# A change to a kernel

A Trainium2 kernel in Tile. Each change is traced through the code before it is run; then its result is given, and at the end why.

## The inputs

From the reference program:

~~~python
D_MODEL = 1024
BATCH = 1
SEQ = 512
DEPTH = 2
GLA_HEADS = 4
GLA_DK = 64
GLA_DV = 128
GLA_RANK = 16
GLA_TAU = 16.0
GLA_CHUNK = 64
DIFF_HEADS = 4
DIFF_DH = 64
DIFF_DV = 2 * DIFF_DH
Q_BLOCK = 128
REL_BUCKETS = 32
REL_MAX_DIST = 128
N_GROUPS = 4
EXPERTS_PER_GROUP = 8
N_EXPERTS = N_GROUPS * EXPERTS_PER_GROUP
TOP_K = 2
D_EXPERT = D_MODEL // 2
RMS_EPS = 1e-6
GLA_QK_W = GLA_HEADS * GLA_DK
GLA_V_W = GLA_HEADS * GLA_DV
DIFF_QK_W = DIFF_HEADS * 2 * DIFF_DH
DIFF_V_W = DIFF_HEADS * DIFF_DV
IN_SPLITS = (GLA_QK_W, GLA_QK_W, GLA_V_W, GLA_V_W, GLA_RANK, GLA_RANK,
             DIFF_QK_W, DIFF_QK_W, DIFF_V_W, D_MODEL, D_MODEL)
D_IN = GLA_QK_W * 2 + GLA_V_W * 2 + GLA_RANK * 2 + DIFF_QK_W * 2 + DIFF_V_W + D_MODEL * 2
kernel_name = 'hybrid_gla_diffattn_hmoe_encoder'
_drawn_inputs = setup_inputs
def setup_inputs(seed: int = 0) -> dict:
    key = jax.random.key(seed)
    ks = jax.random.split(key, 26)
    nrm = lambda k, shape, s: jax.random.normal(k, shape, jnp.float32) * s
    gain = lambda k, shape: 1.0 + 0.05 * jax.random.normal(k, shape, jnp.float32)
    D = D_MODEL
    return {
        'x': nrm(ks[0], (BATCH, SEQ, D), 1.0),
        'c': nrm(ks[1], (BATCH, D), 1.0),
        'w_ada': nrm(ks[2], (DEPTH, D, 6 * D), 0.5 * D ** -0.5),
        'b_ada': nrm(ks[3], (DEPTH, 6 * D), 0.01),
        'norm1_g': gain(ks[4], (DEPTH, D)),
        'norm2_g': gain(ks[5], (DEPTH, D)),
        'w_in': nrm(ks[6], (DEPTH, D, D_IN), D ** -0.5),
        'gla_w_up': nrm(ks[7], (DEPTH, 2, GLA_RANK, GLA_QK_W), GLA_RANK ** -0.5),
        'gla_b_up': nrm(ks[8], (DEPTH, 2, GLA_QK_W), 0.1),
        'gla_norm_g': gain(ks[9], (DEPTH, GLA_DV)),
        'diff_qnorm_g': gain(ks[10], (DEPTH, DIFF_DH)),
        'diff_knorm_g': gain(ks[11], (DEPTH, DIFF_DH)),
        'diff_lambda': nrm(ks[12], (DEPTH, 4, DIFF_DH), 0.1),
        'diff_subnorm_g': gain(ks[13], (DEPTH, DIFF_DV)),
        'rel_bias': nrm(ks[14], (REL_BUCKETS, DIFF_HEADS), 0.5),
        'w_branch_a': nrm(ks[15], (DEPTH, GLA_V_W, D), GLA_V_W ** -0.5),
        'w_branch_b': nrm(ks[16], (DEPTH, DIFF_V_W, D), DIFF_V_W ** -0.5),
        'w_out': nrm(ks[17], (DEPTH, D, D), D ** -0.5),
        'w_router_group': nrm(ks[18], (DEPTH, D, N_GROUPS), D ** -0.5),
        'b_router_group': nrm(ks[19], (DEPTH, N_GROUPS), 0.01),
        'w_router_expert': nrm(ks[20], (DEPTH, D, N_EXPERTS), D ** -0.5),
        'b_router_expert': nrm(ks[21], (DEPTH, N_EXPERTS), 0.01),
        'w_expert_in': nrm(ks[22], (DEPTH, N_EXPERTS, D, 2 * D_EXPERT), D ** -0.5),
        'w_expert_out': nrm(ks[23], (DEPTH, N_EXPERTS, D_EXPERT, D), D_EXPERT ** -0.5),
    }
def setup_inputs(seed=0):
    import zlib
    import numpy as np
    out = dict(_drawn_inputs(seed))
    spreads = {}
    factors = {'b_ada': 3.212,
     'gla_b_up': 5.709,
     'gla_norm_g': 4.387,
     'diff_qnorm_g': 8.0,
     'diff_knorm_g': 8.0,
     'diff_lambda': 5.984,
     'diff_subnorm_g': 4.096,
     'rel_bias': 2.711,
     'b_router_group': 8.0,
     'b_router_expert': 6.913}
    for name, (base, spread) in spreads.items():
        noise = np.random.default_rng([zlib.crc32(name.encode()), seed]).standard_normal(out[name].shape)
        drawn = base * np.exp(spread * noise) if base else spread * noise
        out[name] = __import__('jax').numpy.asarray(drawn.astype(out[name].dtype))
    for name, factor in factors.items():
        out[name] = (out[name] * factor).astype(out[name].dtype)
    return out
~~~

## The kernel

This version passes the check below. Parts that the changes do not touch are left out, as marked.

~~~python
import math
from contextlib import ExitStack
import concourse.bass as bass
import concourse.tile as tile
from concourse import mybir
from concourse.bass import ds
F32 = mybir.dt.float32
F32R = mybir.dt.float32r
BF16 = mybir.dt.bfloat16
I32 = mybir.dt.int32
U8 = mybir.dt.uint8
AF = mybir.ActivationFunctionType
ALU = mybir.AluOpType
AX = mybir.AxisListType
PSUM = bass.MemoryType.PSUM
DRAM = bass.MemoryType.DRAM
P = 128
D = 1024
S = 512
NT = S // P
KT = D // P
H = 4
NE = 32
CAP = 64
NSP = 16
NFIX = 4
GROUPS = [[[(0, 64), (1, 64)], [(2, 64), (3, 64)]],
          [[(6, 64), (7, 64)], [(8, 64), (9, 64)]],
          [[(10, 64), (11, 64)], [(22, 32), (23, 32), (24, 32), (25, 32)]],
          [[(4, 96), (26, 32)], [(5, 96), (27, 32)]],
          [[(12, 64), (13, 64)], [(14, 64), (15, 64)]],
          [[(16, 64), (17, 64)], [(18, 64), (19, 64)]],
          [[(28, 32), (29, 32), (30, 32), (31, 32)], [(20, 64), (21, 64)]]]
WIDE, MEDIUM, SMALL = 4, 6, 22
PLACES = [r for g in GROUPS for p in g for r, _ in p]
FIRST = [sum(len(p) for g in GROUPS[:i] for p in g) for i in range(len(GROUPS))]
MOST = max(sum(len(p) for p in g) for g in GROUPS)
EPS = 1e-6
BUCKETS = [(-511, 15), (-90, 14), (-63, 13), (-45, 12), (-31, 11), (-22, 10), (-15, 9), (-11, 8),
           (-7, 7), (-6, 6), (-5, 5), (-4, 4), (-3, 3), (-2, 2), (-1, 1), (0, 0),
           (1, 17), (2, 18), (3, 19), (4, 20), (5, 21), (6, 22), (7, 23), (8, 24),
           (12, 25), (16, 26), (23, 27), (32, 28), (46, 29), (64, 30), (91, 31), (512, None)]
SPAN = 1024
def build(tc, x_in, c_in, w_ada, b_ada, norm1_g, norm2_g, w_in, gla_w_up, gla_b_up, gla_norm_g,
          diff_qnorm_g, diff_knorm_g, diff_lambda, diff_subnorm_g, rel_bias,
          w_branch_a, w_branch_b, w_out, w_rg, b_rg, w_re, b_re, w1, w2, out, depth=2, dbg=None):
    nc = tc.nc
    top = ExitStack()
    def pool(name, side=None, space=None, bufs=1):
        kw = dict(name=name, bufs=bufs, reuse_waits="tile")
        if side:
            kw["side"] = side
        if space is not None:
            kw["space"] = space
        return tc.tile_pool(**kw)
    cp = top.enter_context(pool("cp"))
    pp = top.enter_context(pool("pp"))
    wp = top.enter_context(pool("wp"))
# ... lines 59 to 65 stand in the diff
        return ps_s.tile([P, 512], F32, tag="s", name=name, bufs=4)
    def const(shape, dt, name):
        return cp.tile(shape, dt, name=name, tag=name)
    ident = const([P, P], F32, "ident")
    nc.gpsimd.memset(ident, 0.0)
    nc.gpsimd.affine_select(ident, ident, pattern=[[-1, P]], compare_op=ALU.not_equal, fill=1.0,
                            base=0, channel_multiplier=1)
    ones = const([P, P], F32, "ones")
    nc.gpsimd.memset(ones, 1.0)
    tri = const([P, 4, P], F32, "tri")
    nc.gpsimd.memset(tri, 1.0 / 16.0)
    def block_diag(t):
        nc.gpsimd.affine_select(t[:, 0:64], t[:, 0:64], pattern=[[0, 64]], compare_op=ALU.is_gt, fill=0.0,
                                base=64, channel_multiplier=-1)
        nc.gpsimd.affine_select(t[:, 64:128], t[:, 64:128], pattern=[[0, 64]], compare_op=ALU.is_ge, fill=0.0,
                                base=-64, channel_multiplier=1)
    for k, (step, chan, op) in enumerate([(1, -1, ALU.is_ge), (-1, 1, ALU.is_ge),
                                          (-1, 1, ALU.is_gt), (1, -1, ALU.is_gt)]):
        nc.gpsimd.affine_select(tri[:, k, :], tri[:, k, :], pattern=[[step, P]], compare_op=op, fill=0.0,
                                base=0, channel_multiplier=chan)
        block_diag(tri[:, k, :])
    chunk_of = const([P, 2], F32, "chunk_of")
    nc.gpsimd.memset(chunk_of, 1.0 / 16.0)
    nc.gpsimd.affine_select(chunk_of[:, 0:1], chunk_of[:, 0:1], pattern=[[0, 1]], compare_op=ALU.is_gt, fill=0.0,
                            base=64, channel_multiplier=-1)
    nc.gpsimd.affine_select(chunk_of[:, 1:2], chunk_of[:, 1:2], pattern=[[0, 1]], compare_op=ALU.is_ge, fill=0.0,
                            base=-64, channel_multiplier=1)
    mask_f = const([P, P], U8, "mask_f")
    mask_b = const([P, P], U8, "mask_b")
    nc.vector.tensor_scalar(mask_f, tri[:, 0, :], 0.0, None, op0=ALU.is_gt)
    nc.vector.tensor_scalar(mask_b, tri[:, 2, :], 0.0, None, op0=ALU.is_gt)
    before = const([P, P], BF16, "before")
    ones_h = const([P, P], BF16, "ones_h")
    nc.gpsimd.memset(ones_h, 1.0)
    nc.gpsimd.memset(before, 1.0)
    nc.gpsimd.affine_select(before, before, pattern=[[1, P]], compare_op=ALU.is_gt, fill=0.0,
                            base=0, channel_multiplier=-1)
    ip_cm = pool("ip")
    ip = ip_cm.__enter__()
    def iota(shape, name, pattern, base=0, chan=0):
        ti = ip.tile([P, 512], I32, tag="iota_i", name=f"{name}_i", bufs=2)
        n = 1
        for v in shape:
            n *= v
        nc.gpsimd.iota(ti[:, :n], pattern=pattern, base=base, channel_multiplier=chan)
        t = const([P, n], F32, name)
        nc.vector.tensor_copy(t, ti[:, :n])
        return t
    slot_no = iota([97], "slot_no", [[1, 97]])
    tok_id = iota([NT], "tok_id", [[-P, NT]], base=S, chan=-1)
    down8 = iota([8], "down8", [[-1, 8]], base=8)
    exp_no = slot_no[:, 0:NE]
    slot_1 = slot_no[:, 1:97]
    caps = iota([8], "caps", [[CAP, 8]], base=CAP)
# ... lines 120 to 123 left out
    place = const([P, NE], F32, "place")
    i0 = 0
    while i0 < NE:
# ... lines 127 to 129 left out
        nc.vector.tensor_copy(place[:, i0:i1], exp_no[:, PLACES[i0]:PLACES[i0] + i1 - i0])
# ... lines 131 to 134 left out
    def bias_table(bp):
# ... lines 136 to 139 left out
        for half in range(2):
            F = wp.tile([P, H, 512], F32, tag="w", name=f"F{half}", bufs=NW)
            o = 512 * half - 511
            for (lo, b), (hi, _) in zip(BUCKETS[:-1], BUCKETS[1:]):
# ... lines 144 to 157 left out
    rows = ap0.tile([P, P], F32, name="rows")
    nc.sync.dma_start(rows[0:8, :], c_in.rearrange("o (k p) -> (o k) p", p=P))
    nc.sync.dma_start(rows[8:24, :], norm1_g.rearrange("l (k p) -> (l k) p", p=P))
    for l_ in range(2):
        nc.sync.dma_start(rows[24 + 32 * l_:56 + 32 * l_, :], b_ada[l_:l_ + 1, 0:4 * D].rearrange("o (k p) -> (o k) p", p=P))
    x = xp.tile([P, NT, D], F32, name="x0", tag="x")
# ... lines 164 to 167 left out
    nc.tensor.transpose(p_[:, 0:88], rows[0:88, :], ident[0:88, 0:88])
# ... lines 169 to 179 left out
    def load_w(src, name):
        t = wp.tile([P, 2048], F32, tag="w", name=name, bufs=NW)
        v = t.rearrange("p (k c) -> p k c", k=src.shape[1])
        nc.sync.dma_start(v, src)
        return v
    def ada_cols(l, j, tp, name):
        t = pp.tile([P, KT], F32, tag=name, name=name, bufs=1)
        v = tp.tile([P, D], F32, tag="bias", name=f"{name}_r", bufs=2)[0:KT, 0:P]
# ... lines 188 to 192 left out
    rows_d = dr.tile([6, 1, D], F32, name="rows_d")
    def ada_ahead(l, j, ap, slot):
        acc = ap.tile([P, D], F32, tag="acc", name=f"acc{l}_{j}", bufs=2)
        for q in range(4):
            w = slot(f"wada{l}_{j}{q}").rearrange("p a n -> p (a n)").rearrange("p (k n) -> p k n", k=2)
            nc.sync.dma_start(w, w_ada[l, q * 256:(q + 1) * 256, j * D:(j + 1) * D].rearrange("(k p) n -> p k n", p=P))
# ... lines 199 to 214 left out
    def ada_row(l, j, name, rp, tp):
        t = rp.tile([P, D], F32, tag=name, name=f"{name}{l}", bufs=1)
        nc.sync.dma_start(t, rows_d[j].broadcast_to([P, D]))
        b = tp.tile([P, D], F32, tag="bias", name=f"b_{name}{l}", bufs=2)
        nc.sync.dma_start(b, b_ada[l:l + 1, j * D:(j + 1) * D].broadcast_to([P, D]))
        nc.vector.tensor_tensor(t, t, b, op=ALU.add)
        return t
# ... lines 222 to 248 left out
    def low_part(lo, src, hi, spare=None):
        flip[0] += 1
        if flip[0] % 4 == 0 if spare is None else spare:
            nc.gpsimd.tensor_tensor(lo, src, hi.bitcast(F32), op=ALU.subtract)
        else:
            nc.vector.tensor_tensor(lo, src, hi.bitcast(F32), op=ALU.subtract)
# ... lines 255 to 258 left out
    def project(src, act, name, sp, natural, evac, ready=(), spare=0):
        nk = src.shape[0] // P
        banks = [mm_bank(f"{name}_b{j}") for j in range(4)]
        for q in range(nk // 4):
            w = ready[q] if q < len(ready) else load_w(src[q * 512:(q + 1) * 512].rearrange("(k p) n -> p k n", p=P), f"{name}_w{q}")
# ... lines 264 to 278 left out
    xs = dr.tile([NT, P, D], F32, name="xs")
# ... lines 280 to 284 left out
    def load_quarter(q):
        w = ap0.tile([P, KT, 2, 256], F32, tag="w0", name=f"wada0_q{q}", bufs=4)
        for a in range(2):
            for i, j in enumerate((1, 0)):
                c0 = j * D + q * 256
# ... lines 290 to 292 left out
    xn = [wp.tile([P, 2, D], F32, tag="w", name=f"xn{t}", bufs=NW) for t in range(2)]
    for t in range(NT):
        nc.scalar.activation(xn[t // 2][:, t % 2, :], x[:, t, :], AF.Square, accum_out=ss0[:, t:t + 1])
    for q in range(4):
        load_quarter(q)
        if q % 2 == 0:
            w = wp.tile([P, 4, 512], F32, tag="w", name=f"qk0_w{q}", bufs=NW)
# ... lines 300 to 323 left out
    for l in range(depth):
        lam_init = 0.8 - 0.6 * math.exp(-0.3 * l)
        def four_h(dt, nm):
            t_ = pp.tile([P, 4, 512], dt, tag="h", name=nm, bufs=KT // 2)
# ... lines 328 to 340 left out
        with pool(f"n1_{l}") as n1:
            def across(k):
                p = s_bank(f"xT{l}_{k}")
                for t in range(NT):
                    src = xn[t // 2][:, t % 2, :] if l == 0 else x[:, t, :]
                    ins = nc.tensor.transpose(p[:, t * P:(t + 1) * P], src[:, k * P:(k + 1) * P], ident)
                    if l == 0:
                        pin(ins)
                return p
            if l == 0:
                ss = ss0
                rstd_of(ss, D, n1)
# ... lines 353 to 355 left out
            else:
# ... lines 357 to 363 left out
                rstd_of(ss, D, n1)
                xg_ = [None] * KT
                for k in range(KT):
                    xg_[k] = n1.tile([P, S], F32, tag="xg", name=f"xg{l}_{k}", bufs=KT)
# ... lines 368 to 472 left out
        def slot_d(nm):
            tag = ("dk", "dv", "dq")[turn_d[0] % 3] if turn_d[0] < 12 else ("dk", "dv")[turn_d[0] % 2]
            turn_d[0] += 1
            return dqp.tile([P, NT, 512], F32, tag=tag, name=nm, bufs=1)
# ... lines 477 to 499 left out
        sg = g.tile([P, NT, 512], F32, name="sg")
# ... lines 501 to 525 left out
        mna = [g.tile([P, 2, 512], F32, tag=nm, name=f"mna{l}_{nm}", bufs=1) for nm in ("st", "so")]
# ... lines 527 to 540 left out
        def evac_gg(j, bank):
            th = g.tile([P, 512], F32, tag="on", name=f"th{l}_{j}", bufs=2)
            nc.scalar.activation(th, bank, AF.Tanh, scale=0.5)
            nc.vector.scalar_tensor_tensor(sg[:, j, :], th, 1.0, bank, op0=ALU.add, op1=ALU.mult)
            v = sg[:, j, :].rearrange("p (h d) -> p h d", h=H)
# ... lines 546 to 554 left out
            sq = wpool.tile([P, NT, P], F32, tag="on", name=f"{name}_sq", bufs=nb)
# ... lines 556 to 560 left out
            on = wpool.tile([P, NT, P], F32, tag="on", name=f"{name}_on", bufs=nb)
# ... lines 562 to 569 left out
        def gla_decays(h):
            n_ = f"g{l}_{h}"
            T = lambda nm, b=2, w=512: g.tile([P, NT, w // NT], F32, tag=nm, name=f"{n_}_{nm}", bufs=b)
# ... lines 573 to 637 left out
        def gla_out(h, qdT, aT, st, so):
# ... lines 639 to 643 left out
            for t in range(NT):
                ts_ = slice(t * P, (t + 1) * P)
                nc.tensor.matmul(po[:, ts_], aT[:, t, :], gv[:, t, hs], start=True, stop=False)
                for s_ in range(2):
                    c0 = t * P + 64 * s_
                    nc.tensor.matmul(po[64 * s_:64 * s_ + 64, ts_], qdT[:, c0:c0 + 64], so[:, 2 * t + s_, :],
                                     start=False, stop=True)
            out_norm(po, sg[:, :, hs], f"{n_}_n", g, oaT, h, 2)
# ... lines 652 to 711 left out
        for h in range(H):
# ... lines 713 to 718 left out
            for c_ in range(2):
                cs = slice(h * P + 64 * c_, h * P + 64 * c_ + 64)
                for src, nm in ((dq, "q"), (dk, "k")):
                    pt = s_bank(f"{n_}_t{nm}{c_}")
                    nd = a.tile([P, NT, 2, 64], F32, tag="on", name=f"{n_}_{nm}n{c_}", bufs=5)
                    nc.vector.tensor_tensor(
                        nd, src[:, :, cs].rearrange("p t (o d) -> p t o d", o=1).broadcast_to([P, NT, 2, 64]),
                        ss8[:, 0 if nm == "q" else 1, :, 2 * h + c_].rearrange(
# ... lines 727 to 729 left out
                    hi_ = a.tile([P, S], F32R, tag=nm + "h", name=f"{n_}_{nm}h{c_}", bufs=2)
                    if nm == "q":
# ... lines 732 to 741 left out
            for qt in range(NT):
# ... lines 743 to 762 left out
                pw = s_bank(f"{m_}_w")
                for k in range(NT):
                    nc.tensor.transpose(pw[:, k * P:(k + 1) * P], es[0][:, k * P:(k + 1) * P], ident)
                wT = a.tile([P, S], F32, tag="on", name=f"{m_}_wT", bufs=5)
# ... lines 767 to 777 left out
                    nc.scalar.activation(dst[4 * n + j], bank, AF.Tanh, scale=0.5)
                project(w_in[l, :, c0 + 512 * n:c0 + 512 * (n + 1)], hact, f"{name}{l}_{n}", d1, False, evac)
        ta, tb, mh, ml = [None] * KT, [None] * KT, [None] * KT, [None] * KT
        gate(3104, ta, slot_b, "ga")
        for n in range(2):
            def evac(j, bank, n=n):
                v = ta[4 * n + j]
                nc.vector.scalar_tensor_tensor(v, v, 1.0, bank, op0=ALU.add, op1=ALU.mult)
            project(w_branch_a[l, :, 512 * n:512 * (n + 1)], lambda k: (oaT[0][k], oaT[1][k]),
                    f"ya{l}_{n}", d1, False, evac)
        a_cm.__exit__(None, None, None)
        dq_cm.__exit__(None, None, None)
        xp_cm = pool(f"xp{l}", side="right")
        xp = xp_cm.__enter__()
        x = xp.tile([P, NT, D], F32, name=f"x{l + 1}", tag="x")
        rw_cm = pool(f"rw_{l}", side="right")
        rw = rw_cm.__enter__()
        wa_cm = pool(f"wa_{l}", side="right")
        wa = wa_cm.__enter__()
        e_cm = pool(f"e_{l}")
        e_ = e_cm.__enter__()
        e2_cm = pool(f"e2_{l}")
        e2 = e2_cm.__enter__()
        gate(4128, tb, slot_a, "gb")
        g1b = ada_row(l, 2, "g1b", e_, e2)
        for t in range(NT):
            nc.sync.dma_start(x[:, t, :], x_src[t])
        half_b = {}
        for n in range(2):
            def evac(j, bank, n=n):
                k = 4 * n + j
                nc.vector.scalar_tensor_tensor(tb[k], tb[k], 1.0, bank, op0=ALU.add, op1=ALU.mult)
                half_b[n] = nc.vector.tensor_tensor(ta[k], ta[k], tb[k], op=ALU.add)
                mh[k] = slot_a(F32R, f"mh{l}_{k}")
                ml[k] = (slot_a if k == 0 else slot_b)(F32R, f"ml{l}_{k}")
                nc.scalar.activation(mh[k], ta[k], AF.Copy)
                low_part(ml[k], ta[k], mh[k])
            project(w_branch_b[l, :, 512 * n:512 * (n + 1)], lambda k: (obT[0][k], obT[1][k]),
                    f"yb{l}_{n}", d1, False, evac)
        wr = rw.tile([P, KT, 36], F32, name="wr")
        nc.gpsimd.dma_start(wr[:, :, 0:4], w_rg[l].rearrange("(k p) n -> p k n", p=P))
        nc.gpsimd.dma_start(wr[:, :, 4:36], w_re[l].rearrange("(k p) n -> p k n", p=P))
        br = rw.tile([P, 36], F32, name="br")
        nc.gpsimd.dma_start(br[:, 0:4], b_rg[l:l + 1, :].broadcast_to([P, 4]))
        nc.gpsimd.dma_start(br[:, 4:36], b_re[l:l + 1, :].broadcast_to([P, 32]))
        sh2 = ada_row(l, 3, "sh2", rw, e2)
        sh2c = ada_cols(l, 3, e2, f"sh2_{l}0")
        brs = rw.tile([P, 36], F32, name="brs")
        shT = e_.tile([P, KT, 36], F32, tag="tm", name=f"shT{l}", bufs=2)
        p = s_bank(f"brs{l}_p")
        nc.vector.tensor_tensor(shT, wr, sh2c.rearrange("p (k o) -> p k o", o=1).broadcast_to([P, KT, 36]), op=ALU.mult)
# ... lines 829 to 835 stand in the diff
            nc.vector.scalar_tensor_tensor(G2, G2, 1.0, n2, op0=ALU.add, op1=ALU.mult)
            g2b = ada_row(l, 5, "g2b", rw, e2)
            if l + 1 < depth:
                gain[l + 1] = ada_cols(l + 1, 1, e2, f"gain{l + 1}")
                nc.vector.scalar_tensor_tensor(gain[l + 1], gain[l + 1], 1.0, g1r[:, l + 1, :], op0=ALU.add, op1=ALU.mult)
                shift[l + 1] = ada_cols(l + 1, 0, e2, f"shift{l + 1}")
        e2_cm.__exit__(None, None, None)
        ea_cm = pool(f"ea_{l}", side="right")
        ea = ea_cm.__enter__()
        R = ea.tile([P, NT, NE], F32, name="R")
        G = ea.tile([P, NT, NE], F32, name="G")
        turn_D = [0]
        def slot_D(dt, shape, name):
            turn_D[0] += 1
            return (ea if turn_D[0] % 2 else mp).tile(shape, dt, tag="Dt", name=name, bufs=1)
        def evac_x(n):
            def evac(j, bank):
                ns = slice(512 * n, 512 * (n + 1))
                tm = e_.tile([P, 512], F32, tag="tm", name=f"tm{l}_{n}{j}", bufs=2)
                nc.vector.scalar_tensor_tensor(tm, bank, 0.5, g1b[:, ns], op0=ALU.mult, op1=ALU.mult)
                nc.vector.tensor_tensor(x[:, j, ns], x[:, j, ns], tm, op=ALU.add)
            return evac
        project(w_out[l, :, 0:512], lambda k: (mh[k], ml[k]), f"wo{l}_0", d1, True, evac_x(0))
        lgt = rw.tile([P, NT, 36], F32, name=f"lgt{l}", tag="lgt")
        ss = rw.tile([P, NT], F32, name=f"ss2_{l}", tag="ss2")
        hT, xG = {}, {}
        for n in range(2):
            for t, v in enumerate(four_h(F32, f"hT{l}_{n}")):
                hT[t, n] = v
        for t in (0, 2):
            for i, v in enumerate(four_h(F32, f"xG{l}_{t}")):
                xG[t + i // 2, i % 2] = v
        lg0 = rw.tile([P, NT, 36], F32, name=f"lg0_{l}", tag="lg0")
        ssh = rw.tile([P, 2, NT], F32, name=f"ssh_{l}", tag="ssh")
        def scaled(t, n):
            ns = slice(512 * n, 512 * (n + 1))
            nc.scalar.activation(hT[t, n], x[:, t, ns], AF.Square, accum_out=ssh[:, n, t:t + 1])
            nc.vector.tensor_tensor(xG[t, n], x[:, t, ns], G2[:, ns], op=ALU.mult)
        def turned(t, n):
            pt = s_bank(f"hT{l}_{t}{n}p")
            for k in range(4):
                ins = nc.tensor.transpose(pt[:, k * P:(k + 1) * P], xG[t, n][:, k * P:(k + 1) * P], ident)
                if n:
                    tc.keep_in_program_order(ins)
            nc.scalar.activation(hT[t, n], pt, AF.Copy)
        def route(pr, t, n):
            for k in range(4):
                ins = nc.tensor.matmul(pr, hT[t, n][:, k * P:(k + 1) * P], wr[:, 4 * n + k, :], start=(k == 0), stop=(k == 3))
                if n:
                    tc.keep_in_program_order(ins)
        def root(t):
            nc.vector.tensor_tensor(ss[:, t:t + 1], ssh[:, 0, t:t + 1], ssh[:, 1, t:t + 1], op=ALU.add)
            rstd_of(ss[:, t:t + 1], D, rw)
# ... lines 889 to 908 left out
        def assign(a, b, make, before_it):
            nt = b - a
            vt = lambda nm, n, dt=F32: make(nt * n, nm, dt).rearrange("p (t n) -> p t n", t=nt)
            def first_max(dst, val, top, n, tmp, nm):
                tt(tmp, val, bc3(top, n), op=ALU.is_equal)
                tt(tmp, tmp, row3(down8[:, 8 - n:8], nt, n), op=ALU.mult)
                mx_ = make(nt, nm)
# ... lines 916 to 922 left out
            es_, ev = in_groups(vt(f"es_{a}", 32)), vt(f"ev{a}", 8)
            tt(es_, in_groups(lgt[:, a:b, 4:36]), both(ohg, ev)[0], op=ALU.mult)
            rsum(ev, es_.rearrange("p t g e -> p t e g"))
            m1, m2 = make(nt, f"m1{a}"), make(nt, f"m2{a}")
            oh1, oh2, e2_, t8 = vt(f"oh1{a}", 8), vt(f"oh2{a}", 8), vt(f"e2{a}", 8), vt(f"t8{a}", 8)
# ... lines 928 to 936 left out
            return dict(all=Mh, Mh=before_it + [Mh[:, t, :] for t in range(nt)], gl=gl, gm=gm, ohg=ohg, ev=ev, m1=m1, m2=m2, oh1=oh1,
                        oh2=oh2, t8=t8, t4=t4, mk=mk, e2=e2_, make=make, a=a)
# ... lines 939 to 949 left out
        def gates(d, G_):
# ... lines 951 to 972 left out
            gk = d["e2"]
# ... lines 974 to 977 left out
        def one_hot(D_, R_, widths):
            e0 = c0 = 0
            while e0 < len(widths):
                w, e1 = widths[e0], e0 + 1
                while e1 < len(widths) and widths[e1] == w:
                    e1 += 1
                n = e1 - e0
                ins = nc.vector.tensor_tensor(
# ... lines 986 to 989 left out
            return ins
        def gather_into(bank, k, D_, W, ts):
            for t in ts:
                for kk in range(2):
# ... lines 994 to 996 left out
                    ins = nc.tensor.matmul(o_, xG[t, n_][:, cs], D_[t].bitcast(F32), start=(t == 0 and kk == 0),
                                           stop=(t == NT - 1 and kk == 1))
                    if t < 2:
                        tc.keep_in_program_order(ins)
# ... lines 1001 to 1030 left out
        else:
# ... lines 1032 to 1058 left out
            early = assign(0, 2, lambda n, nm, dt=F32: ea.tile([P, n], dt, name=nm), [])
            D0 = slot_D(F32R, [P, NT, 256], f"D{l}_0")
# ... lines 1061 to 1106 left out
        mp = mp_cm.__enter__()
        tok_i = mp.tile([P, S], I32, tag="Sm", name=f"tok_i{l}", bufs=2)
        nc.gpsimd.iota(tok_i, pattern=[[-1, S]], base=S, channel_multiplier=0)
        nc.gpsimd.tensor_copy(tok_no, tok_i)
        late = assign(2, 4, lambda n, nm, dt=F32: r.tile([P, n], dt, name=nm), early["Mh"])
# ... lines 1112 to 1118 left out
        def select(oh, n, name):
            picked = []
            for src, nm in ((R, "R"), (G, "G")):
                d = mp.tile([P, MOST, NT], F32, tag="c" + nm, name=f"{name}_c{nm}", bufs=2)[:, 0:n]
                for a in range(0, n, 4):
                    m_ = min(4, n - a)
                    t2 = mp.tile([P, 4, NT, NE], F32, tag="t2", name=f"{name}_t2{nm}{a}", bufs=1)[:, 0:m_]
                    nc.vector.tensor_tensor(t2, src.rearrange("p (o t) e -> p o t e", o=1).broadcast_to([P, m_, NT, NE]),
                                            oh[:, a:a + m_].rearrange("p n (o e) -> p n o e", o=1).broadcast_to([P, m_, NT, NE]), op=ALU.mult)
                    nc.vector.tensor_reduce(d[:, a:a + m_], t2, axis=AX.X, op=ALU.add)
                picked.append(d.rearrange("p n t -> p t n"))
            return picked
        def order():
            cnt, key, rk = (r.tile([P, NE], F32, name=nm) for nm in ("cnt", "key", "rk"))
            nc.vector.tensor_copy(cnt, pk_[:, 2 * NE:3 * NE])
            nc.vector.scalar_tensor_tensor(key, cnt, float(NE), tie, op0=ALU.mult, op1=ALU.add)
            sq_ = mp.tile([P, NE, NE], F32, tag="Dt", name=f"sq_{l}", bufs=1)
# ... lines 1136 to 1139 left out
            tt(oh_p, across(rk, NE), along(place, NE), op=ALU.is_equal)
# ... lines 1141 to 1146 left out
            for first in (MEDIUM, SMALL):
                nc.vector.tensor_scalar(un, rk, float(first), 32.0, op0=ALU.is_ge, op1=ALU.mult)
                tt(ext, ext, un, op=ALU.subtract)
            tt(cnt, cnt, ext, op=ALU.subtract)
            u3 = mp.tile([P, NE, 8], F32, tag="Sm", name=f"u3_{l}", bufs=2)
# ... lines 1152 to 1170 left out
            nc.vector.tensor_scalar(base, base, 1.0, float(CAP), op0=ALU.add, op1=ALU.mult)
            tt(oh_u, ue(exp_no), uj(uf), op=ALU.is_equal)
            uq = mp.tile([P, NSP, NE], F32, tag="Sm", name=f"uq_{l}", bufs=2)
# ... lines 1174 to 1183 left out
            nc.vector.tensor_copy(npair, nf)
        def holds(Gc, n, name):
            tgs = mp.tile([P, NT, 2 + 2 * MOST], F32R, tag="tgs", name=f"{name}_tgs", bufs=2)
            nc.vector.tensor_copy(tgs[:, :, 0], tok_id)
            nc.vector.tensor_copy(tgs[:, :, 1], tok_id)
            nc.vector.tensor_copy(tgs[:, :, 2:2 + n], Gc)
            nc.vector.tensor_tensor(tgs[:, :, 2 + n:2 + 2 * n], Gc, tgs[:, :, 2:2 + n].bitcast(F32), op=ALU.subtract)
            return tgs
        def hots(Rc, widths, name, ts, Dt=None):
            if Dt is None:
                Dt = slot_D(F32R, [P, NT, 256], f"{name}_D")
            for t in ts:
                ins = one_hot(Dt[:, t, 0:sum(widths)], Rc[:, t, :], widths)
            return Dt, ins
        def gather(W, name):
            xg = mp.tile([P, KT, 256], F32, tag="xg", name=f"{name}_x", bufs=2)
            def step(k):
                gather_into(gbank[k], k, [D0[:, t, 0:W] for t in range(NT)], W, range(2, NT))
                nc.scalar.activation(xg[:, k:k + 2, 0:W], gbank[k][:, 0:2 * W].rearrange("p (k s) -> p k s", k=2), AF.Copy)
            return xg, [lambda k=k: step(k) for k in range(0, KT, 2)]
        def marks(Dt, tgs, n, s_, first, hs, name):
            d0 = P * s_
            pi = s_bank(f"{name}_i")
            for t in range(NT):
                queued(nc.tensor.matmul, pi[:, 0:2 + 2 * n], Dt[:, t, d0:d0 + P], tgs[:, t, 0:2 + 2 * n], start=(t == 0), stop=(t == NT - 1))
            tg = mp.tile([P, 2], F32, tag="tok", name=f"{name}_tok", bufs=6)
            tok, gt = tg[:, 0:1], tg[:, 1:2]
            nc.vector.tensor_copy(tok, pi[:, 0:1])
            for i, h_ in enumerate(hs):
                g0 = 2 + first + i
                nc.vector.tensor_reduce(gt[h_], pi[h_, g0:g0 + n + 1:n], axis=AX.X, op=ALU.add)
            return tok, gt
        def fetch(toks, name):
            rows_ = mp.tile([P, 2, 2, 512], F32, tag="rows", name=f"{name}_r", bufs=1)
            nc.gpsimd.memset(rows_[:, 0:len(toks)], 0.0)
            for s_, tok in enumerate(toks):
                idx = mp.tile([P, 1], I32, tag="idx", name=f"{name}{s_}_idx", bufs=2)
                nc.vector.tensor_scalar(idx, tok, -1.0, float(S), op0=ALU.mult, op1=ALU.add)
                for n_ in range(2):
                    nc.gpsimd.indirect_dma_start(out=rows_[:, s_, n_, :], out_offset=None, in_=hrow[l][n_],
                                                 in_offset=bass.IndirectOffsetOnAxis(ap=idx, axis=0),
                                                 bounds_check=S - 1, oob_is_err=False)
            return rows_
        def bring(got, name):
            toks, rows_ = got
            xg = mp.tile([P, KT, 256], F32, tag="xg", name=f"{name}_x", bufs=2)
            for s_ in range(len(toks)):
                for n_ in range(2):
                    pt = s_bank(f"{name}_xT{s_}{n_}")
                    for k in range(4):
                        queued(nc.tensor.transpose, pt[:, k * P:(k + 1) * P], rows_[:, s_, n_, k * P:(k + 1) * P], ident)
# ... lines 1235 to 1244 stand in the diff
            pl, tag, nb = first_tags[n] if n < len(first_tags) else tags[(n - len(first_tags)) % len(tags)]
            return pl.tile([P, 2, D], F32, tag=tag, name=name, bufs=nb)
        def part(wd, e, rs, cs, t_):
            v = t_.rearrange("p a d -> p (a d)").rearrange("p (k n) -> p k n", n=cs.stop - cs.start)
            if isinstance(e, int):
# ... lines 1250 to 1256 stand in the diff
            def rows(k, n):
                q = k // 2
                if q not in held:
                    held[q] = part(wd, e, slice(q * 256, (q + 1) * 256), slice(0, D), place_for(f"{name}{q}"))
                return held[q][:, k % 2, 512 * n:512 * (n + 1)]
            return rows
        def by_columns(wd, e, name):
            held = {}
            def rows(k, n):
                if n not in held:
                    held[n] = part(wd, e, slice(0, 512), slice(512 * n, 512 * (n + 1)), place_for(f"{name}{n}"))
                return held[n][:, k, :]
            return rows
        def one_by_one(wd, e, buf):
            def rows(k, n):
                if n == 0:
                    nc.sync.dma_start(buf, wd[l][ds(e, 1), k * P:(k + 1) * P, :].rearrange("e p n -> p (e n)"))
                return buf[:, 512 * n:512 * (n + 1)]
            return rows
        queue = [None]
        def queued(op, *a, **kw):
            if queue[0] is None:
                queue[0] = op(*a, **kw)
            else:
                with tc.issue_after(queue[0].ins):
                    queue[0] = op(*a, **kw)
            return queue[0]
        class Slots:
            def __init__(self, w1s, w2s, widths, first, s_, name, split=False):
                self.split, self.marks = split, None
                self.w1s, self.w2s, self.s_, self.name = w1s, w2s, s_, name
                self.first = first
                self.hs, c0 = [], 0
                for w in widths:
                    self.hs.append(slice(c0, c0 + w))
                    c0 += w
                self.parts = [(i, slice(a, a + 32)) for i, h_ in enumerate(self.hs) for a in range(h_.start, h_.stop, 32)]
            def hidden(self, lo=0, hi=KT, between={}):
                xg, d0, name = self.xg, P * self.s_, self.name
                if lo == 0:
                    if steps:
                        steps.pop(0)()
                        steps.pop(0)()
                    self.pgu = [mm_bank(f"{name}_gu{n_}") for n_ in range(2)]
                pgu = self.pgu
                for k in range(lo, hi):
                    if steps and k and k % 2 == 0:
                        steps.pop(0)()
                    ws = [[w(k, n_) for w in self.w1s] for n_ in range(2)]
                    for n_ in range(2):
                        for i, h_ in self.parts:
                            queued(nc.tensor.matmul, pgu[n_][h_, :], xg[:, k, d0 + h_.start:d0 + h_.stop],
                                   ws[n_][i], start=(k == 0), stop=(k == KT - 1))
                    if k in between:
                        between[k]()
                if hi < KT:
                    return
                self.mark()
# ... lines 1315 to 1321 stand in the diff
                if self.marks is None:
                    self.marks = marks(D0, tgs0, 4, self.s_, self.first, self.hs, self.name)
            def turn(self):
# ... lines 1325 to 1331 stand in the diff
                py = [mm_bank(f"{name}_y{n}") for n in range(2)]
                ni = range(len(self.parts))
                if self.split:
                    order_ = [(n, k, i) for n in range(2) for k in range(4) for i in ni]
                else:
                    order_ = [(n, k, i) for k in range(4) for n in range(2) for i in ni]
                for n, k, i in order_:
                    e, h_ = self.parts[i]
                    queued(nc.tensor.matmul, py[n][h_, :], self.hT[:, k * P + h_.start:k * P + h_.stop],
                           self.w2s[e](k, n), start=(k == 0), stop=(k == 3))
                for n in range(2):
                    self.parted(py, n)
            def parted(self, py, n):
                ym = sh2
                if n == 0:
                    y = mp.tile([P, 2, D], F32R, tag="y", name=f"{self.name}_y", bufs=2)
                    self.yh, self.yl = y[:, 0, :], y[:, 1, :]
                ns = slice(512 * n, 512 * (n + 1))
                nc.vector.tensor_tensor(ym[:, ns], py[n], g2b[:, ns], op=ALU.mult)
                nc.scalar.activation(self.yh[:, ns], ym[:, ns], AF.Copy)
                if self.split:
                    nc.vector.tensor_tensor(self.yl[:, ns], ym[:, ns], self.yh[:, ns].bitcast(F32), op=ALU.subtract)
                else:
                    low_part(self.yl[:, ns], ym[:, ns], self.yh[:, ns])
            def add(self, t, n):
                ns = slice(512 * n, 512 * (n + 1))
                pc_ = s_bank(f"{self.name}_c{t}{n}")
                queued(nc.tensor.matmul, pc_, self.Sm[:, t * P:(t + 1) * P], self.yh[:, ns], start=True, stop=False)
                queued(nc.tensor.matmul, pc_, self.Sm[:, t * P:(t + 1) * P], self.yl[:, ns], start=False, stop=True)
                nc.vector.tensor_tensor(x[:, t, ns], x[:, t, ns], pc_, op=ALU.add)
            def combine(self, lo=0, hi=2 * NT):
                for j in range(lo, hi):
                    self.add(j // 2, j % 2)
        def start(gi):
            p_, nm = FIRST[gi], f"m{l}_{gi}"
            widths = [w for p in GROUPS[gi] for _, w in p]
            n = len(widths)
            Rc, Gc = select(oh_p[:, p_:p_ + n, :], n, nm)
            return hots(Rc, widths, nm, range(NT))[0], holds(Gc, n, nm), n
        def find(Dt, tgs, n, us_, name):
            for u_ in us_:
                u_.marks = marks(Dt, tgs, n, u_.s_, u_.first, u_.hs, u_.name)
            toks = [u_.marks[0] for u_ in us_]
            return toks, fetch(toks, name)
        def passes(gi):
            us_, p_, first = [], FIRST[gi], 0
            for s_, places in enumerate(GROUPS[gi]):
                ws = [w for _, w in places]
                final = gi == len(GROUPS) - 1 and s_ == 1
                es_ = [p if gi == 0 else nc.sync.value_load(eid[0:1, p:p + 1], min_val=0, max_val=NE - 1)
                       for p in range(p_ + first, p_ + first + len(ws))]
                nm = f"m{l}_{gi}{s_}"
                us_.append(Slots([ahead(w1, e, f"{nm}_w1{i}") for i, e in enumerate(es_)],
                                 [(by_columns if final else ahead)(w2, e, f"{nm}_w2{i}") for i, e in enumerate(es_)],
                                 ws, first, s_, nm, final))
                first += len(ws)
            return us_
        def rest():
            queue[0] = None
            n_more = nc.values_load(npair[0:1, 0:1], min_val=0, max_val=8)
            with tc.If(n_more > 0):
                with tc.For_i(0, n_more, 1) as it:
                    nm = f"m{l}_d"
                    es_ = [nc.sync.value_load(uid[0:1, ds(it * 2 + i, 1)], min_val=0, max_val=NE - 1) for i in range(2)]
# ... lines 1396 to 1402 stand in the diff
                    u.hidden()
                    u.turn()
                    u.result()
                    u.combine()
            queue[0] = None
        _, ins = hots(R[:, :, 0:4], [64] * 4, f"m{l}_0", range(2, NT), D0)
        with tc.issue_after(ins.ins):
            gates(early, G[:, 0:2])
            gates(late, G[:, 2:4])
            order()
        tgs0 = holds(G[:, :, 0:4], 4, f"m{l}_0")
        xg, steps = gather(256, f"m{l}_0")
        us = passes(0)
        for u in us:
            u.xg = xg
        last = nxt = got = None
        for gi in range(len(GROUPS)):
            now = us
            for s_, u in enumerate(now):
# ... lines 1422 to 1428 stand in the diff
                        for w in u.w2s:
                            w(k, 0)
                    us[1].hidden(0, 2)
                elif u.split:
                    u.hidden(0, 4)
                    last.combine()
                    u.hidden(4)
                    u.turn()
                    last = None
                else:
                    def between():
                        nonlocal got
                        u.mark()
                        if ask:
                            got = find(*nxt, later, f"m{l}_{gi + 1}")
                        last.combine(0, 3)
                    u.hidden(2 if gi == 0 else 0, between={4: between})
                    last.combine(3, 6)
                if not u.split:
                    u.turn()
                if last:
                    last.combine(6)
                if s_ == len(now) - 1 and gi + 1 < len(GROUPS):
                    us = later
                    xg = bring(got, f"m{l}_{gi + 1}")
                    for v in us:
                        v.xg = xg
                    if gi == len(GROUPS) - 2:
                        for w, k in [(w, k) for k in (0, 2) for w in u.w2s] + [(w, 0) for w in us[0].w1s]:
                            w(k, 0)
                        rest()
                u.result()
                last = u
        for n in range(2):
            ns = slice(512 * n, 512 * (n + 1))
            for t in range(NT):
                last.add(t, n)
                dst = xs[t] if l + 1 < depth else out[0, t * P:(t + 1) * P, :]
                nc.sync.dma_start(dst[:, ns], x[:, t, ns])
        mp_cm.__exit__(None, None, None)
        r_cm.__exit__(None, None, None)
        m_cm.__exit__(None, None, None)
        wb_cm.__exit__(None, None, None)
        ea_cm.__exit__(None, None, None)
        wa_cm.__exit__(None, None, None)
        rw_cm.__exit__(None, None, None)
        x_src = xs
    if dbg == "mix":
        for t in range(NT):
            nc.sync.dma_start(out[0, t * P:(t + 1) * P, :], x[:, t, :])
    xp_cm.__exit__(None, None, None)
    top.close()
# ... lines 1481 to 1502 left out
~~~

## The check

Each version is built for the chip and then run in the instruction-level simulator with its race detector on. The run must end, and the outputs must be finite and agree with the reference within bounds. A version can fail by a data race, a semaphore race, a deadlock, NaN or inf, wrong values, a read of memory that it has not written, or a refusal by the build. The simulator fills memory that was never written with NaN and refuses most reads of bytes that still belong to an earlier tile. Tile gives a tile its slot at its first write; tiles of one tag take their slots in the order in which the code first writes them, while other ready work may be reordered; a deadlock over slots is found when the kernel is built. The race detector takes semaphore waits and drains, with what follows from them, as order. Queue order serves between TensorE's matmuls and transposes, except in the row-tile case below; on another engine it does not order a compute instruction's write after an earlier compute instruction's read, whatever the distance. It also counts as data races, when nothing orders them, two engines on one PSUM bank and 32-partition quadrant, reads included; two matmuls from different row tiles of one tiling mode into one bank and quadrant; and two Pool instructions in which different Q7 cores both read or both write the same 16 partitions, the cores being counted from each operand's start partition. A wait on an engine's compute instruction covers its earlier compute instructions. Most reads of SBUF or PSUM bytes last written under another tensor's name are refused, padding included.

## Change 1, to the kernel above

~~~diff
--- before.py
+++ after.py
@@ -59,7 +59,7 @@
     ps_m = top.enter_context(pool("ps_m", space=PSUM))
     ps_s = top.enter_context(pool("ps_s", space=PSUM))
     dr = top.enter_context(pool("dr", space=DRAM))
-    NW, NWA, NWB = 4, 3, 1
+    NW, NWA, NWB = 4, 3, 2
     def mm_bank(name):
         return ps_m.tile([P, 512], F32, tag="mm", name=name, bufs=4)
     def s_bank(name):
@@ -829,7 +829,7 @@
         nc.vector.tensor_reduce(brs, shT.rearrange("p k n -> p n k"), axis=AX.X, op=ALU.add)
         nc.tensor.matmul(p[:, 0:36], ones, brs, start=True, stop=True)
         nc.vector.tensor_tensor(brs, p[:, 0:36], br, op=ALU.add)
-        G2 = ada_row(l, 4, "G2", rw, e2)
+        G2 = ada_row(l, 4, "G2", e_, e2)
         n2 = e2.tile([P, D], F32, tag="bias", name=f"n2_{l}", bufs=2)
         nc.sync.dma_start(n2, norm2_g[l:l + 1, :].broadcast_to([P, D]))
         with tc.issue_after(half_b[0].ins):
@@ -1235,10 +1235,10 @@
                     nc.scalar.activation(xg[:, 4 * n_:4 * n_ + 4, s_ * P:(s_ + 1) * P],
                                          pt.rearrange("p (k s) -> p k s", k=4), AF.Copy)
             return xg
-        turn = [0]
+        turn, last_load = [0], [None]
         t_a, t_b, t_w, t_h = [(wa, "wa", NWA)], [(wb, "wb", NWB)], [(wp, "w", NW)], [(pp, "h", KT // 2)]
         tags = t_a * NWA + t_b * NWB + t_w * NW + t_h * (KT // 2)
-        first_tags = t_a * NWA + t_w * NW + t_h + t_b * NWB + [(mp, "xg", 2), (mp, "y", 2), (mp, "y", 2)] + t_h * (KT // 2 - 1)
+        first_tags = t_a * NWA + t_w * NW + t_h + t_b * NWB + [(mp, "xg", 2), (mp, "rows", 1), (mp, "y", 2), (mp, "y", 2)] + t_h * (KT // 2 - 1)
         def place_for(name):
             n = turn[0]
             turn[0] += 1
@@ -1250,7 +1250,7 @@
                 src = wd[l, e, rs, cs].rearrange("(k p) n -> p k n", p=P)
             else:
                 src = wd[l][ds(e, 1), rs, cs].rearrange("e (k p) n -> p (e k) n", p=P)
-            nc.sync.dma_start(v, src)
+            last_load[0] = nc.sync.dma_start(v, src)
             return v
         def ahead(wd, e, name):
             held = {}
@@ -1315,7 +1315,7 @@
                 tok, gt = self.marks
                 self.Sm = mp.tile([P, S], F32R, tag="Sm", name=f"{name}_S", bufs=2)
                 nc.vector.tensor_scalar(self.Sm, tok_no, tok, None, op0=ALU.is_equal)
-                self.h = mp.tile([P, 512], F32, tag="sg", name=f"{name}_sg", bufs=2)
+                self.h = mp.tile([P, 512], F32, tag="sg", name=f"{name}_sg", bufs=1)
                 nc.scalar.activation(self.h, pgu[0], AF.Silu)
                 nc.vector.scalar_tensor_tensor(self.h, self.h, gt, pgu[1], op0=ALU.mult, op1=ALU.mult)
             def mark(self):
@@ -1325,7 +1325,7 @@
                 ph = s_bank(f"{self.name}_hT")
                 for k in range(4):
                     queued(nc.tensor.transpose, ph[:, k * P:(k + 1) * P], self.h[:, k * P:(k + 1) * P], ident)
-                self.hT = mp.tile([P, 512], F32, tag="hTe", name=f"{self.name}_hTe", bufs=2)
+                self.hT = mp.tile([P, 512], F32, tag="hTe", name=f"{self.name}_hTe", bufs=1)
                 nc.scalar.activation(self.hT, ph, AF.Copy)
             def result(self):
                 name = self.name
@@ -1396,7 +1396,8 @@
                     Rc, Gc = select(oh_u[:, ds(it * 2, 2), :], 2, nm)
                     for i in range(2):
                         nc.vector.tensor_scalar(Rc[:, :, i], Rc[:, :, i], base[:, ds(it * 2 + i, 1)], None, op0=ALU.subtract)
-                    bufs = (G2, mp.tile([P, 2, D], F32, tag="y", name=f"{nm}_w", bufs=2)[:, 0, :])
+                    both_w = mp.tile([P, 2, D], F32, tag="y", name=f"{nm}_w", bufs=2)
+                    bufs = (both_w[:, 0, :], both_w[:, 1, :])
                     u = Slots([one_by_one(w1, e, b) for e, b in zip(es_, bufs)],
                               [one_by_one(w2, e, b) for e, b in zip(es_, bufs)], [CAP, CAP], 0, 0, nm)
                     u.xg = bring(find(hots(Rc, [CAP, CAP], nm, range(NT))[0], holds(Gc, 2, nm), 2, [u], nm), nm)
@@ -1422,7 +1423,13 @@
                 ask = gi + 1 < len(GROUPS) and s_ == (1 if gi == 0 else 0)
                 if ask:
                     nxt = start(gi + 1)
-                    later = passes(gi + 1)
+                    if gi == 0:
+                        for w, k in [(w, k) for k in (2, 4, 6) for w in u.w1s] + [(w, k) for k in (0, 2) for w in u.w2s]:
+                            w(k, 0)
+                        with tc.issue_after(last_load[0].ins):
+                            later = passes(gi + 1)
+                    else:
+                        later = passes(gi + 1)
                 if gi == 0 and s_ == 0:
                     u.hidden()
                     for k in (0, 2):
~~~

### Trace

**Step 1. The hunks.**
- `NWB` goes from 1 to 2. Tag "wb" gains one [P,2,D] F32 slot, and `tags` and `first_tags` lengthen.
- `G2` moves from pool `rw` to pool `e_`.
- `turn, last_load`: a cell for the latest weight DMA. `first_tags` gains one more wb and `(mp, "rows", 1)`.
- `part` records its `dma_start`.
- "sg" goes from `bufs=2` to `bufs=1`; it holds `self.h`.
- "hTe" goes from `bufs=2` to `bufs=1`; it holds `self.hT`.
- In `rest()`, the weight buffers become both halves of one "y" tile instead of `G2` and half of a y tile.
- At gi 0, s_ 1, the other weights of that pass are loaded early, and `passes(1)` is placed behind `last_load`.

**Step 2. Space.** One [P,2,D] F32 tile is 2·1024·4 = 8192 bytes per partition. In the expert phase wb gains 8192; `rw` loses G2 (4096), "sg" loses 2048 and "hTe" loses 2048, so the net is 0. In the earlier phase `e_` gains 4096 and `rw` loses 4096. Where `mp` and `wb` open relative to `e_` is left out, so no larger sum can be formed.

**Step 3. G2's lifetime.** G2 is written by `ada_row(l, 4, "G2", e_, e2)` and the following `scalar_tensor_tensor`. Its printed reader is `scaled`, in `xG[t, n] = x * G2`. Its other printed reader, `bufs = (G2, ...)` in `rest()`, is removed, and `evac_x` keeps `e_` open through the w_out projection. The exit of `e_cm` is left out; nothing printed uses G2 late.

**Step 4. The weight rotation at group 0.** Each expert needs 4 w1 tiles and 2 w2 tiles, so 24 for four experts. `first_tags` now has 3+4+1+2+4+3 = 17 entries.
- Indices 0–7 are us[0]'s w1: wa×3, w×4, h.
- Indices 8–11 are us[0]'s w2: wb, wb, xg, rows.
- Indices 12–13 (y, y) are us[1]'s w1 for k=0, through `us[1].hidden(0, 2)`.
- Indices 14–19 come from the new early loop over k=2,4,6: h, h, h, wa, wa, wa.
- Indices 20–23 are us[1]'s w2: wb, wb, w, w.

Does a slot come back in time? Index 17 reuses the wa slot of index 0, read by us[0]'s hidden at k=0 and 1. Indices 20 and 21 reuse indices 8 and 9, read by us[0].result(), which is written before the s_=1 trip. Indices 22 and 23 reuse w slots from us[0]'s w1. Every release precedes in code.

**Step 5. The "rows" and "y" tags as weight space.** `rows_` is [P,2,2,512] F32, also 8192 bytes, with one slot. Index 11 is read in us[0].result(); the first `fetch` runs in us[1]'s `between` at k=4, after that. Indices 12 and 13 are read by `us[1].hidden(0, 2)`, issued before us[0]'s `parted` asks for a "y". The gather's xg and index 10 fill the two xg slots; index 10 is free after us[0].result(), ahead of `bring` for group 1. All three close in code order.

**Step 6. issue_after on `passes(1)`.** It puts the `nc.sync.value_load` calls behind load 23 on SP. Could load 23 need what those registers feed? It waits for w slots read by us[0], and group 0's expert indices are plain integers (`p if gi == 0`). No loop.

**Step 7. "sg" with one slot.** `self.h` is written at the end of `hidden` and last read by `turn`. The order is us[0].hidden, us[1].hidden(0,2) (which returns at `hi < KT`), us[0].turn, then the rest of us[1]. Elsewhere `turn` always follows its own `hidden` before the next finishes, in `rest()` too, since the outer `u.turn()` precedes it. One slot is enough.

**Step 8. "hTe" with one slot.** `self.hT` is written in `turn` and last read by the matmuls of `result`. In an ordinary trip `u.turn()` is followed by `u.result()` before another `turn`. At gi=5, s_=1 (`gi == len(GROUPS) - 2`, last pass) the code order is:
- `u.turn()` writes the outer hT into the only slot;
- `last.combine(6)`, then `bring`;
- `rest()`, whose loop body runs `u.hidden()`, `u.turn()`, `u.result()` on an inner Slots;
- the outer `u.result()`, the last reader of the outer hT.

The inner `turn` makes `mp.tile([P, 512], F32, tag="hTe", ..., bufs=1)`, same pool and tag, and its first write needs the slot the outer tile holds. With two slots it had its own.

**Step 9. Can the outer result be hoisted before the inner turn?** `queue[0] = None` at the end of `rest()` removes the chain from its first matmul, so that chain alone does not forbid it. The outer result's `py` banks, however, are "mm" tiles, and tiles of one tag are first written in code order. The inner `pgu` and inner `py` come first in the code. The inner `py` matmuls read the inner hT. So:
- inner hT waits for the release of outer hT;
- outer hT is released by outer `py` matmuls;
- outer `py` may be first written only after inner `py`;
- inner `py` needs inner hT.

The cycle is closed whichever way ready work is reordered. The "y" tag also puts outer `parted` after the inner y tiles. Does a run-time `n_more` of 0 avoid it? The block inside `tc.If(n_more > 0)` is traced and given slots at build whatever the value.

**Step 10. The `rest()` buffers.** `both_w` takes one y slot and the inner `parted` the other. The previous pass's y is finished by `last.combine(6)`, and the outer y is not yet made, so two suffice. Each half is [P,1024], which `one_by_one` fills by DMA per k before the matmuls read it. Nothing is unwritten.

**Step 11. Weighing.** The early loads, the borrowed rows slot and the split y buffer hold in the printed lines. Left-out pool boundaries leave a small chance of a space refusal or a late use of G2. The single hTe slot gives a cycle between the outer pass of group 5 and the pass inside the loop, independent of data and schedule. The forecast is a slot deadlock found at the build.

Verdict before the run: it deadlocks (chance of passing: 5 in 100).

### Result

The version deadlocked.

~~~text
DeadlockException: Deadlock detected!
Tile m0_d_hTe_7624 (needed by I-7448, BassTileConditionalBlock from kernel.py::1392) is waiting for a slot of tag 'hTe' of pool 'mp_0' (bufs=1); all of that tag's slots are held by m0_51_hTe_7383.
If the tiles on a line above must be live at the same time, raise bufs= for their tag or give some of them another tag.
  line 1506, in kernel: with tile.TileContext(nc) as tc:
~~~

## Trying a fix

Steps 8 and 9 found it: `m0_d_hTe_7624`, needed by the conditional block at 1392, awaits the sole `hTe` slot, held by `m0_51_hTe_7383`. The loop pass needs other storage; its own `self.h` serves after the transposes and keeps `bufs=1`.

~~~diff
--- before.py
+++ after.py
@@ -1326,5 +1326,5 @@
                 for k in range(4):
                     queued(nc.tensor.transpose, ph[:, k * P:(k + 1) * P], self.h[:, k * P:(k + 1) * P], ident)
-                self.hT = mp.tile([P, 512], F32, tag="hTe", name=f"{self.name}_hTe", bufs=1)
+                self.hT = self.h if self.name == f"m{l}_d" else mp.tile([P, 512], F32, tag="hTe", name=f"{self.name}_hTe", bufs=1)
                 nc.scalar.activation(self.hT, ph, AF.Copy)
             def result(self):
~~~

The loop pass no longer asks for an `hTe` slot. Its four transposes read `self.h` into `ph` before the copy overwrites it, and the outer `turn` has already finished with the `sg` slot. Shapes and dtypes agree, and no space is added. The inner `result` frees `sg` before group 6 needs it. A hidden second fault in the rows, y or left-out pool boundaries remains possible, but the printed lifetimes favour a pass. Chance of passing: 84 in 100.

The patched version passed the check.

The run confirms that the block gets its slots and that the first fault hid no second one in this check; the patched version was not run on a chip. The patch cures the fault and keeps every line of the change except where the loop pass puts its `hT`. That pass now holds its "sg" slot through its `result`. Nothing printed shows whether `n_more` was above 0 in the run, so the loop pass's values may not have been exercised. `bufs=2` on "hTe" would also separate the two tiles, at 2048 more bytes per partition, which no run tested.

## Why change 1 failed

The rule is that a tag with one slot holds one live tile, and that a conditional block, scheduled as one unit, cannot start while all slots of a tag it needs are held by tiles that it does not use. The build's message states the missing slot. The outer `u.result()` cannot go first, because its "mm" tiles come after the block's in the code and tiles of one tag are first written in that order. Before the change, `bufs=2` gave the inner tile its own slot.

On a chip. The build stops while the instructions are being ordered, so no program exists and nothing reaches a chip.

The trace in hindsight. Step 8 decided it. Step 9 draws the closing edge from the "mm" order; the message names only the two hT tiles, so that edge rests on the rule for tiles of one tag and on the printed order of the code.

Step 4's count holds: 24 tiles, 17 entries in `first_tags`, 14 to 16 on the remaining h slots, 17 to 19 on wa, 20 and 21 on wb, 22 and 23 on w. Its release check names only 17 and 20 to 23, but the patched version keeps the same rotation and passes.

Steps 2 and 3 rested in part on left-out pool boundaries. The patched version keeps `NWB`, the `G2` move, "rows" and the early loads, so the result settles those doubts for the check: space suffices and `G2` is not used too late. Step 7's single "sg" slot also stands, and in the loop pass it now carries the inner hT as well.

To carry over. When a tag's `bufs` is cut, look for a tile written before a conditional block or loop and read after it, while the block's body allocates the same tag.
